# A change to a kernel

A Trainium2 kernel in raw Bass. Each change is traced through the code before it is run; then its result is given, and at the end why.

## The inputs

From the reference program:

~~~python
D_MODEL = 2048
BATCH = 1
SEQ = 512
DEPTH = 1
CHUNK = 64
WINDOW = 128
WINDOW_CHUNKS = WINDOW // CHUNK
ROPE_THETA = 10000.0
EPS = 1e-6
Q_BLOCK = 128
MASK_VALUE = -1e30
A_HEADS = 16
A_KV_HEADS = 2
A_HEAD_DIM = 64
A_WIDTH = A_HEADS * A_HEAD_DIM
B_HEADS = 8
B_Q_LORA = 512
B_KV_LORA = 256
B_NOPE = 128
B_ROPE = 64
B_V = 128
B_WIDTH = B_HEADS * B_V
MIX_WIDTH = A_WIDTH + B_WIDTH
A_Q_COLS = A_WIDTH
A_K_COLS = A_KV_HEADS * A_HEAD_DIM
A_V_COLS = A_KV_HEADS * A_HEAD_DIM
A_G_COLS = A_WIDTH
B_CQ_COLS = B_Q_LORA
B_CKV_COLS = B_KV_LORA
B_KR_COLS = B_ROPE
B_G_COLS = B_WIDTH
IN_COLS = A_Q_COLS + A_K_COLS + A_V_COLS + A_G_COLS + B_CQ_COLS + B_CKV_COLS + B_KR_COLS + B_G_COLS
kernel_name = "hybrid_swa_sink_mla_gated_block"
_drawn_inputs = setup_inputs
def setup_inputs(seed: int = 0) -> dict:
    key = jax.random.key(seed)
    ks = jax.random.split(key, 10)
    f32 = jnp.float32
    x = jax.random.normal(ks[0], (BATCH, SEQ, D_MODEL), f32)
    norm_in_w = 1.0 + 0.02 * jax.random.normal(ks[1], (D_MODEL,), f32)
    w_in = jax.random.normal(ks[2], (D_MODEL, IN_COLS), f32) * D_MODEL ** -0.5
    sinks_a = jax.random.normal(ks[3], (A_HEADS,), f32)
    q_a_norm_w = 1.0 + 0.02 * jax.random.normal(ks[4], (B_Q_LORA,), f32)
    w_q_b = jax.random.normal(ks[5], (B_Q_LORA, B_HEADS * (B_NOPE + B_ROPE)), f32) * B_Q_LORA ** -0.5
    kv_a_norm_w = 1.0 + 0.02 * jax.random.normal(ks[6], (B_KV_LORA,), f32)
    w_kv_b = jax.random.normal(ks[7], (B_KV_LORA, B_HEADS * (B_NOPE + B_V)), f32) * B_KV_LORA ** -0.5
    w_out = jax.random.normal(ks[8], (MIX_WIDTH, D_MODEL), f32) * MIX_WIDTH ** -0.5
    final_norm_w = 1.0 + 0.02 * jax.random.normal(ks[9], (D_MODEL,), f32)
    return {"x": x, "norm_in_w": norm_in_w, "w_in": w_in, "sinks_a": sinks_a,
            "q_a_norm_w": q_a_norm_w, "w_q_b": w_q_b, "kv_a_norm_w": kv_a_norm_w,
            "w_kv_b": w_kv_b, "w_out": w_out, "final_norm_w": final_norm_w}
def setup_inputs(seed=0):
    import zlib
    import numpy as np
    out = dict(_drawn_inputs(seed))
    spreads = {}
    factors = {'norm_in_w': 8.0,
     'sinks_a': 8.0,
     'q_a_norm_w': 8.0,
     'kv_a_norm_w': 8.0,
     'final_norm_w': 2.786}
    for name, (base, spread) in spreads.items():
        noise = np.random.default_rng([zlib.crc32(name.encode()), seed]).standard_normal(out[name].shape)
        drawn = base * np.exp(spread * noise) if base else spread * noise
        out[name] = __import__('jax').numpy.asarray(drawn.astype(out[name].dtype))
    for name, factor in factors.items():
        out[name] = (out[name] * factor).astype(out[name].dtype)
    return out
~~~

## The kernel

This version passes the check below. Parts that the changes do not touch are left out, as marked.

~~~python
from contextlib import ExitStack
import concourse.bass as bass
import numpy as np
from concourse import mybir
ALU = mybir.AluOpType
ACT = mybir.ActivationFunctionType
AX = mybir.AxisListType
F32 = mybir.dt.float32
F32R = mybir.dt.float32r
BF16 = mybir.dt.bfloat16
P = 128
D_MODEL, SEQ = 2048, 512
# ... lines 13 to 19 left out
B_SCALE = (B_NOPE + B_ROPE) ** -0.5
K_IN = D_MODEL // P
TOK = SEQ // P
# ... lines 23 to 26 left out
CE = 1024
# ... lines 28 to 36 left out
WO0 = PB0 + 12
CHUNKS = WO0 + 32
RAW, HL = 2, 4
# ... lines 40 to 46 left out
A_QUADS, A_CHUNKS = 4, SEQ // CHUNK
# ... lines 48 to 69 left out
def build(nc, w_stream, x_t, x_nat, gains, final_w, tables, out):
    with ExitStack() as ctx:
        def sem(name):
            return ctx.enter_context(nc.semaphore(name))
# ... lines 74 to 86 left out
        KB = 1024
# ... lines 88 to 94 left out
        w_raw = at("w_raw", [P, RAW, CE], F32, region(RAW * CE * 4))
        w_hi = at("w_hi", [P, HL, CE], F32R, region(HL * CE * 4))
        w_lo = at("w_lo", [P, HL, CE], F32R, region(HL * CE * 4))
# ... lines 98 to 113 left out
        fin = at("fin", [P, TOK, 3], F32, region(48))
# ... lines 115 to 124 left out
        fw = at("fw", [P, D_MODEL], F32, r_ckv)
# ... lines 126 to 135 left out
        xs = at("xs", [P, 2, CE], F32, r4)
        sq = at("sq", [P, 2, CE], F32, r4 + 8 * KB)
        sq_hi = at("sq_hi", [P, SEQ], F32R, r4 + 10 * KB)
        sq_lo = at("sq_lo", [P, SEQ], F32R, r4 + 12 * KB)
        acc = at("acc", [P, CE], F32, r4 + 16 * KB)
# ... lines 141 to 161 left out
        mx_hi = [at(f"mx_hi{j}", [P, 2, SEQ], F32R, o) for j, o in enumerate(m_at)]
        mx_lo = [at(f"mx_lo{j}", [P, 2, SEQ], F32R, o + 4 * KB) for j, o in enumerate(m_at)]
        y = at("y", [P, TOK, D_MODEL], F32, r4)
        junk = at("junk", [P, SEQ], F32, r4 + 32 * KB)
        y_gained = at("y_gained", [P, SEQ], F32, r4 + 34 * KB)
        fin_t = at("fin_t", [P, 4], F32, region(16))
        low_scores = at("low_scores", [P, P], F32, region(512))
        HALF = SEQ // 2
        assert place[0] <= nc.sbuf_usable_end, place[0]
        xs_at = [xs[:, 0, :], xs[:, 1, :]] + [mixed[:, 2 * i:2 * i + 2, :].rearrange("p a b -> p (a b)") for i in range(2)]
        sq_at = [acc[:, :], sq[:, 0, :], sq[:, 1, :]] + [mixed[:, 2 * i:2 * i + 2, :].rearrange("p a b -> p (a b)") for i in range(2, 7)]
        B = [bank(f"bank{i}") for i in range(8)]
        def turned(w):
            u, n = w % 8, P * (w % 4 + 1)
            return B[T_BANK[u]][:, 0:n]
        w_landed = [sem(f"w_landed{i}") for i in range(RAW)]
        w_hi_ready, w_lo_ready, w_used = sem("w_hi_ready"), sem("w_lo_ready"), sem("w_used")
        x_landed = [sem(f"x_landed{i}") for i in range(XS)]
        second_landed, w_first, k0_low = sem("second_landed"), sem("w_first"), sem("k0_low")
        x_first, x_hi_ready, x_lo_ready, x_squared, x_summed = sem("x_first"), sem("x_hi_ready"), sem("x_lo_ready"), sem("x_squared"), sem("x_summed")
        gains_landed, tables_landed, rot_landed = sem("gains_landed"), sem("tables_landed"), sem("rot_landed")
        fold_landed, kr_folded = sem("fold_landed"), sem("kr_folded")
        y0_landed, y_landed = sem("y0_landed"), sem("y_landed")
        consts_set = sem("consts_set")
        norm_hi, norm_sum, norm_total, norm_root, norm_recip = sem("norm_hi"), sem("norm_sum"), sem("norm_total"), sem("norm_root"), sem("norm_recip")
        proj_done, proj_evac, gate_evac = sem("proj_done"), sem("proj_evac"), sem("gate_evac")
        rotated, lat_scaled, lat_hi, lat_lo = sem("rotated"), sem("lat_scaled"), sem("lat_hi"), sem("lat_lo")
        v_turned, v_kept, squares = sem("v_turned"), sem("v_kept"), sem("squares")
        a_zeroed, a_q_hi, a_q_lo, a_kv_hi, a_kv_lo = sem("a_zeroed"), sem("a_q_hi"), sem("a_q_lo"), sem("a_kv_hi"), sem("a_kv_lo")
        a_scores, a_summed, a_max, a_shift, a_exp, a_recip, a_probs = sem("a_scores"), sem("a_summed"), sem("a_max"), sem("a_shift"), sem("a_exp"), sem("a_recip"), sem("a_probs")
        a_low = sem("a_low")
        a_turned, a_pt_hi, a_pt_lo, a_pv, a_out = sem("a_turned"), sem("a_pt_hi"), sem("a_pt_lo"), sem("a_pv"), sem("a_out")
        gate_silu, gated = sem("gate_silu"), sem("gated")
        cqs_split, b_hi, b_lo = sem("cqs_split"), sem("b_hi"), sem("b_lo")
        b_rot_evac, b_rot, b_rot_hi, b_rot_lo = sem("b_rot_evac"), sem("b_rot"), sem("b_rot_hi"), sem("b_rot_lo")
        b_low_kept = sem("b_low_kept")
# ... lines 198 to 204 stand in the diff
        def _(sp):
            sp.dma_start(xs_at[0], w_stream[0, :, :]).then_inc(w_landed[0], 16)
            sp.dma_start(xs_at[1], x_t[0, :, :]).then_inc(second_landed, 16)
            for j in range(1, 8):
                if j == RAW:
                    sp.wait_ge(k0_low, 1)
                elif j > RAW:
                    sp.wait_ge(w_lo_ready, j - 1)
                sp.dma_start(w_raw[:, j % RAW, :], w_stream[j, :, :]).then_inc(w_landed[j % RAW], 16)
                if j >= XS - 1:
                    sp.wait_ge(x_lo_ready, max(1, j - XS + 1))
                    sp.wait_ge(x_squared, max(1, j - XS + 1))
                sp.dma_start(xs_at[(j + 1) % XS], x_t[j, :, :]).then_inc(x_landed[(j + 1) % XS], 16)
            with sp.Fori(0, (CHUNKS - 8) // RAW) as i:
                for s in range(RAW):
                    sp.wait_ge(w_lo_ready, RAW * i + (7 + s))
                    sp.dma_start(w_raw[:, s, :], w_stream[bass.ds(RAW * i + (8 + s), 1), :, :].rearrange("a p c -> (a p) c"))\
                        .then_inc(w_landed[s], 16)
            for t in range(TOK - 1):
                sp.wait_ge(o_scaled_act, t + 1)
                sp.dma_start(out[0, P * t:P * t + P, 0:CE], y[:, t, 0:CE]).then_inc(stored, 16)
                sp.wait_ge(o_scaled, t + 1)
                sp.dma_start(out[0, P * t:P * t + P, CE:], y[:, t, CE:]).then_inc(stored, 16)
            sp.wait_ge(o_scaled, TOK)
            sp.dma_start(out[0, P * 3:, 3 * SEQ:], y[:, 3, 3 * SEQ:]).then_inc(stored, 16)
            sp.wait_ge(o_scaled_act, TOK)
            sp.dma_start(out[0, P * 3:, 0:SEQ], y[:, 3, 0:SEQ]).then_inc(stored, 16)
            sp.wait_ge(o_scaled, TOK + 1)
            sp.dma_start(out[0, P * 3:, CE:3 * SEQ], y[:, 3, CE:3 * SEQ]).then_inc(stored, 16)
            sp.wait_ge(stored, 16 * (2 * TOK + 2))
        @block.gpsimd
        def _(pool):
            def low_part(c, s):
                pool.wait_ge(w_hi_ready, c + 1)
                pool.tensor_tensor(w_lo[:, s % HL, :], w_raw[:, s % RAW, :], w_hi[:, s % HL, :].bitcast(F32), ALU.subtract)\
                    .then_inc(w_lo_ready, 1)
            def b_tile_low(p, j):
                n, par = 6 * p + SPLIT[j], p % 2
                pool.wait_ge(b_hi, n + 1)
                src = b_tmp[:, n % 2, :]
                if j in (1, 2):
                    dst, hi = vb_lo[par][:, 2 * j - 2:2 * j, :], vb_hi[par][:, 2 * j - 2:2 * j, :]
                    src = src.rearrange("p (a b) -> p a b", a=2)
                else:
                    dst, hi = (kn_lo, kn_hi) if j in (0, 3) else (qn_lo, qn_hi)
                    dst, hi = dst[par][:, j in (3, 6), :], hi[par][:, j in (3, 6), :]
                pool.tensor_tensor(dst, src, hi.bitcast(F32), ALU.subtract).then_inc(b_lo, 1)
            def mixed_low(j):
                pool.wait_ge(m_hi, j + 1)
                if j == 6:
                    pool.wait_ge(b_lo, 6 * PAIRS)
                pool.tensor_tensor(mx_lo[j][:, :, :], mixed[:, 2 * j:2 * j + 2, :], mx_hi[j][:, :, :].bitcast(F32), ALU.subtract)\
                    .then_inc(m_lo_pool, 1)
            b_head = PB0 + AHEAD + 2
            pool.wait_ge(w_lo_ready, 8)
            with pool.Fori(8 // HL, KR0 // HL) as i:
                for s in range(HL):
                    low_part(HL * i + s, s)
            for c in range(KR0 // HL * HL, KR0):
                low_part(c, c)
            for c in range(KR0, KR0 + 2):
                own = w_hi[:, c % HL, :].rearrange("p (k c) -> p k c", k=8)[:, :, 64:]
# ... lines 267 to 269 left out
            assert (KR0 + 2) % HL == 0
            with pool.Fori((KR0 + 2) // HL, b_head // HL) as i:
                for s in range(HL):
                    low_part(HL * i + s, s)
            for c in range(b_head // HL * HL, b_head):
                low_part(c, c)
            for ct in range(2):
                pool.wait_ge(gate_silu, 12 + ct + 1)
                pool.wait_ge(a_out, 12 + 5)
                pool.tensor_tensor(mixed[:, 6 + ct, :], mixed[:, 6 + ct, :], gate_tmp[:, ct, :], ALU.mult).then_inc(gated, 1)
            for p in range(PAIRS):
                for f in range(len(B_PIECES)):
                    if p < PAIRS - 1 and f == B_ROTARY_SUM:
                        pool.wait_ge(b_rot_evac, p + 2)
                        pool.tensor_tensor(t3[:, :], t1[:, :], t2[:, :], ALU.add).then_inc(b_rot, 1)
# ... lines 285 to 294 left out
            head = WO0 + 8
            for c in range(WO0 + 4 + AHEAD, head):
                low_part(c, c)
            with pool.Fori(0, 3) as n:
                for s in range(8):
                    low_part(8 * n + (head + s), head + s)
                    if s == 4:
                        pool.wait_ge(y_landed, 16 * 4)
                        for t in range(TOK):
                            pool.wait_ge(o_squared, 4 * n + (t + 2))
                            cols = bass.ds(SEQ * n, SEQ)
                            pool.tensor_tensor(y[:, t, cols], y[:, t, cols], fw[:, cols], ALU.mult).then_inc(o_gained, 1)
        @block.scalar
        def _(act):
            def high_part(c, s):
                act.wait_ge(w_landed[s % RAW], 8 * (c - s % RAW) + 16)
                if not isinstance(c, int) or c >= HL:
                    act.wait_ge(w_used, c - (HL - 1))
                act.activation(w_hi[:, s % HL, :], w_raw[:, s % RAW, :], ACT.Copy).then_inc(w_hi_ready, 1)
            def x_high(j):
                q = (j + 1) % XS
                act.wait_ge(x_landed[q], 16 * ((j + 1) // XS + (q >= 2)))
                for h in range(2):
                    k = 2 * j + h
                    ins = act.activation(x_hi[:, k, :], xs_at[q][:, SEQ * h:SEQ * h + SEQ], ACT.Copy, scale=g_in[:, k:k + 1])
                ins.then_inc(x_hi_ready, 1)
            def x_square(j):
                if j == 0:
                    act.activation(sq_at[0].rearrange("p (a b) -> p a b", a=2), xs[:, :, SEQ:], ACT.Square).then_inc(x_squared, 1)
                else:
                    act.activation(sq_at[j], xs_at[(j + 1) % XS], ACT.Square).then_inc(x_squared, 1)
# ... lines 326 to 331 left out
            for u in range(2):
                half = slice(SEQ // 2 * u, SEQ // 2 * u + SEQ // 2)
                act.activation(w_hi[:, 0, half], xs[:, 0, half], ACT.Copy).then_inc(w_first, 1)
            act.wait_ge(second_landed, 16)
            act.activation(w_hi[:, 0, SEQ:], xs[:, 1, 0:SEQ], ACT.Copy).then_inc(w_hi_ready, 1)
            act.wait_ge(gains_landed, 16)
            act.activation(x_hi[:, 1, :], xs[:, 1, SEQ:], ACT.Copy, scale=g_in[:, 1:2]).then_inc(x_hi_ready, 1)
# ... lines 339 to 346 left out
            def root(n, total, width):
                act.wait_ge(norm_total, n)
                act.wait_ge(consts_set, 2)
                act.activation(t2[:, :], total, ACT.Sqrt, bias=eps[:, :], scale=1.0 / width).then_inc(norm_root, 1)
# ... lines 351 to 357 left out
            def a_split_q(t):
                act.wait_ge(a_scores, 4 * t)
                for e in range(2):
                    h = slice(64 * e, 64 * e + 64)
                    act.activation(qs[h, :, :, e, :], mixed[h, 2 * t:2 * t + 2, :].rearrange("p m (c q) -> p m c q", q=CHUNK), ACT.Copy)\
                        .then_inc(a_q_hi, 1)
            for c in range(GT0):
# ... lines 365 to 376 left out
                if c == CQ0:
                    root(1, B[7][:, :], D_MODEL)
                if c == QA0:
                    act.wait_ge(proj_evac, T_KR)
                    act.activation(sq[:, 0, :], ckv[:, :, :].rearrange("p a b -> p (a b)"), ACT.Square).then_inc(squares, 1)
                    act.activation(sq[:, 1, :], cq[:, 0:2, :].rearrange("p a b -> p (a b)"), ACT.Square).then_inc(squares, 1)
                    act.wait_ge(norm_sum, 1)
                    act.activation(acc[:, :], cq[:, 2:4, :].rearrange("p a b -> p (a b)"), ACT.Square).then_inc(squares, 1)
# ... lines 385 to 390 left out
            def a_exps(t, u):
                slot = u % 2
                act.wait_ge(a_shift, A_QUADS * t + u + 1)
                st = st_a[:, slot, :, :]
                for k in range(4):
                    act.activation(B[4][:, P * k:P * k + P], pa[:, slot, k, :], ACT.Exp,
                                   bias=st[:, 1, k:k + 1], scale=A_SCALE, accum_out=st[:, 3, k:k + 1])
# ... lines 398 to 437 left out
            def b_rotary_high(p, h):
                own = slice(64 * h, 64 * h + 64)
                act.wait_ge(b_rot, p + 1)
                act.activation(qr[p % 2][own, h, :], t3[own, :], ACT.Copy, scale=B_SCALE).then_inc(b_rot_hi, 1)
            def b_tile_high(p, j):
                idx, n = PB_TILES * p + TILE_POS[j], 6 * p + SPLIT[j]
                par, bk = p % 2, B[idx % 4]
                scale = B_SCALE if j >= 5 else 1.0
                act.wait_ge(proj_done, T_PB + idx + 1)
                if p > 0:
                    act.wait_ge(b_lo, n - 1)
                    act.activation(b_tmp[:, n % 2, :], bk[:, :], ACT.Copy, scale=scale)
# ... lines 450 to 453 left out
                act.activation(dst, src, ACT.Copy, scale=scale).then_inc(b_hi, 1)
            def b_expo(w):
# ... lines 456 to 465 left out
                act.activation(B[4 + u % 2][:, 0:n], B[4 + u % 2][:, 0:n], ACT.Exp, bias=st_b[:, u % 4, 0:1], scale=-1.0,
# ... lines 467 to 474 left out
            def mixed_high(j):
# ... lines 476 to 487 left out
                act.activation(mx_hi[j][:, :, :], mixed[:, 2 * j:2 * j + 2, :], ACT.Copy).then_inc(m_hi, 1)
# ... lines 489 to 533 left out
                    .then_inc(y0_landed if n == 0 else y_landed, 16)
            act.dma_start(fw[:, :], final_w[:, :]).then_inc(y_landed, 16)
            mixed_high(7)
            def out_squares(n):
                for t in range(TOK):
                    act.wait_ge(o_evac, 4 * n + (t + 5))
                    act.wait_ge(o_squared, 4 * n + (t + 1))
                    act.activation(junk[:, :], y[:, t, bass.ds(SEQ * n, SEQ)], ACT.Square, accum_out=sumsq[:, t, bass.ds(n, 1)]).then_inc(o_squared, 1)
            act.sem_inc(o_squared, 1)
            for s in range(4, 8):
                c = WO0 + AHEAD + s
                high_part(c, c)
            out_squares(0)
            with act.Fori(1, 3) as n:
                for s in range(8):
                    high_part(8 * n + (WO0 + AHEAD + s), WO0 + AHEAD + s)
                out_squares(n)
            for s in range(8 - AHEAD):
                c = WO0 + 24 + AHEAD + s
                high_part(c, c)
            for t in range(TOK - 1):
                act.wait_ge(o_evac, 12 + t + 5)
                act.wait_ge(o_squared, 12 + t + 1)
                act.activation(junk[:, :], y[:, t, 3 * SEQ:], ACT.Square, accum_out=sumsq[:, t, 3:4]).then_inc(o_squared, 1)
                act.wait_ge(o_sum, t + 1)
                act.activation(fin[:, t, 1:2], fin[:, t, 0:1], ACT.Sqrt, bias=eps[:, :], scale=1.0 / D_MODEL).then_inc(o_root, 1)
                act.wait_ge(o_recip, t + 1)
# ... lines 561 to 569 stand in the diff
            act.activation(fin[:, 3, 1:2], fin_t[:, 1:2], ACT.Sqrt, bias=fin_t[:, 3:4]).then_inc(o_root, 1)
            act.wait_ge(o_recip, 4)
            act.wait_ge(o_gained, 12)
            for h in range(2):
                ys = y[:, 3, SEQ * h:SEQ * h + SEQ]
                act.activation(ys, ys, ACT.Copy, scale=fin[:, 3, 2:3]).then_inc(o_scaled_act, 1)
            act.wait_ge(o_scaled_act, 5)
            act.dma_start(out[0, P * 3:, SEQ:CE], y[:, 3, SEQ:CE]).then_inc(stored, 16)
        @block.vector
        def _(dve):
            dve.memset(ones[:, :], 1.0).then_inc(consts_set, 1)
            dve.memset(eps[:, :], EPS).then_inc(consts_set, 1)
            dve.memset(v_t[:, 0:CHUNK], 0.0)
            dve.sem_inc(a_pt_lo, 1)
            dve.sem_inc(a_out, 1)
            dve.sem_inc(b_pt_lo, 1)
            dve.sem_inc(b_out, 1)
            dve.sem_inc(o_evac, 4)
            dve.wait_ge(gains_landed, 16)
            dve.tensor_scalar(neg_sinks[:, :], sinks, -1.0, None, ALU.mult).then_inc(consts_set, 1)
            def w_low(c):
                dve.wait_ge(w_hi_ready, c + 1)
                dve.tensor_tensor(w_lo[:, c % HL, :], w_raw[:, c % RAW, :], w_hi[:, c % HL, :].bitcast(F32), ALU.subtract).then_inc(w_lo_ready, 1)
            def x_sum(i):
                dve.wait_ge(x_squared, i + 1)
                if i >= 2:
                    dve.wait_ge(x_summed, i - 1)
                dve.tensor_tensor(acc[:, :], acc[:, :], sq_at[i], ALU.add).then_inc(x_summed, 1)
            def x_low(k, raw):
                return dve.scalar_tensor_tensor(out=x_lo[:, k, :], in0=raw, scalar=g_in[:, k:k + 1], op0=ALU.mult,
                                                in1=x_hi[:, k, :].bitcast(F32), op1=ALU.subtract)
            dve.wait_ge(w_landed[0], 16)
            for u in range(2):
                half = slice(SEQ // 2 * u, SEQ // 2 * u + SEQ // 2)
                dve.tensor_scalar(x_hi[:, 0, half], xs[:, 0, SEQ + SEQ // 2 * u:SEQ + SEQ // 2 * u + SEQ // 2], g_in[:, 0:1], None, ALU.mult)\
                    .then_inc(x_first, 1)
            dve.wait_ge(w_first, 2)
            dve.tensor_tensor(w_lo[:, 0, 0:SEQ], xs[:, 0, 0:SEQ], w_hi[:, 0, 0:SEQ].bitcast(F32), ALU.subtract).then_inc(k0_low, 1)
# ... lines 608 to 610 left out
            dve.tensor_tensor(w_lo[:, 0, SEQ:], xs[:, 1, 0:SEQ], w_hi[:, 0, SEQ:].bitcast(F32), ALU.subtract).then_inc(w_lo_ready, 1)
# ... lines 612 to 630 left out
            dve.tensor_tensor(t1[:, :], acc[:, 0:SEQ], acc[:, SEQ:CE], ALU.add).then_inc(norm_hi, 1)
# ... lines 632 to 635 left out
            dve.tensor_tensor(cos_r[:, :], cos_r[:, :], rstd[:, :], ALU.mult)
            dve.tensor_tensor(sin_r[:, :], sin_r[:, :], rstd[:, :], ALU.mult).then_inc(consts_set, 1)
            dve.wait_ge(consts_set, 4)
            def rotate_terms(src, cos, sin, count, evac=proj_evac):
                dve.tensor_tensor(t1[:, :], src[:, :], cos[:, :], ALU.mult)
                for q in range(4):
                    o = q ^ 1
                    ins = dve.tensor_tensor(t2[32 * q:32 * q + 32, :], src[32 * o:32 * o + 32, :], sin[32 * q:32 * q + 32, :], ALU.mult)
# ... lines 644 to 647 left out
            for g in range(A_KV_HEADS):
                for h in range(2):
                    ins = dve.tensor_tensor(k_dup[64 * h:64 * h + 64, g, :], t1[64 * g:64 * g + 64, :], t2[64 * g:64 * g + 64, :], ALU.add)
            ins.then_inc(rotated, 1)
            dve.wait_ge(proj_done, 2)
            dve.tensor_tensor(v_t[:, CHUNK:], B[1][:, :], rstd[:, :], ALU.mult).then_inc(proj_evac, 1)
            for j in range(CKV_T):
                dve.wait_ge(proj_done, 3 + j)
                dve.tensor_tensor(ckv[:, j, :], B[2 + j][:, :], rstd[:, :], ALU.mult).then_inc(proj_evac, 1)
            for j in range(CQ_T):
                dve.wait_ge(proj_done, T_CQ + 1 + j)
                dve.tensor_tensor(cq[:, j, :], B[4 + j][:, :], rstd[:, :], ALU.mult).then_inc(proj_evac, 1)
            dve.wait_ge(squares, 3)
            dve.tensor_tensor(t3[:, :], sq[:, 0, 0:SEQ], sq[:, 0, SEQ:CE], ALU.add).then_inc(norm_hi, 1)
            halves(t3[:, :], t1_r, t2_r, 2).then_inc(norm_sum, 1)
            dve.tensor_tensor(sq[:, 1, :], sq[:, 1, :], acc[:, :], ALU.add).then_inc(squares, 1)
            dve.wait_ge(squares, 4)
            dve.wait_ge(norm_sum, 2)
            dve.tensor_tensor(sq[:, 0, 0:SEQ], sq[:, 1, 0:SEQ], sq[:, 1, SEQ:CE], ALU.add).then_inc(norm_hi, 1)
# ... lines 667 to 670 left out
            for j in range(CKV_T):
                ins = dve.scalar_tensor_tensor(out=ckv[:, j, :], in0=ckv[:, j, :], scalar=g_kv[:, j:j + 1], op0=ALU.mult,
                                               in1=t3[:, :], op1=ALU.mult)
# ... lines 674 to 678 left out
            for j in range(CQ_T):
                ins = dve.scalar_tensor_tensor(out=cq[:, j, :], in0=cq[:, j, :], scalar=g_q[:, j:j + 1], op0=ALU.mult,
                                               in1=t3[:, :], op1=ALU.mult)
# ... lines 682 to 692 left out
            dve.tensor_tensor(t3[:, :], t1[:, :], t2[:, :], ALU.add).then_inc(norm_hi, 1)
# ... lines 694 to 705 left out
            def turn_queries(m):
# ... lines 707 to 709 left out
                dve.tensor_tensor(mixed[:, m, :], t1[:, :], t2[:, :], ALU.add).then_inc(rotated, 1)
            def a_maxima(t, u):
                slot, n = u % 2, A_QUADS * t + u
                st = st_a[:, slot, :, :]
# ... lines 714 to 717 left out
                if u == 0:
                    dve.memset(pa[:, slot, 0:2, 0:CHUNK], MASK_VALUE)
                for c in range(2):
                    skip = unseen if c == 0 else 0
                    by_part = B[4 + c][:, :].rearrange("p (l m b) -> p m b l", l=2, m=2)
                    ins = dve.reduce_sum(pa[:, slot, 2 * c:2 * c + 2, skip:], by_part[:, :, skip:, :], AX.X)
                ins.then_inc(a_summed, 1)
                dve.wait_ge(a_summed, n + 1)
                dve.reduce_max(st[:, 0, :], pa[:, slot, :, :], AX.X).then_inc(a_max, 1)
                dve.wait_ge(a_max, 2 * n + 1)
                dve.scalar_tensor_tensor(out=st[:, 1, :], in0=st[:, 0, :], scalar=-A_SCALE, op0=ALU.mult,
                                         in1=neg_sinks[:, of_quad], op1=ALU.min).then_inc(a_max, 1)
                dve.wait_ge(a_max, 2 * n + 2)
                dve.tensor_tensor(st[:, 2, :], st[:, 1, :], sinks[:, of_quad], ALU.add).then_inc(a_shift, 1)
            def a_normalise(t, u):
                slot, n = u % 2, A_QUADS * t + u
                st = st_a[:, slot, :, :]
                dve.wait_ge(a_exp, n + 1)
                dve.tensor_tensor(st[:, 5, :], st[:, 3, :], st[:, 4, :], ALU.add).then_inc(a_recip, 1)
# ... lines 737 to 739 left out
                dve.tensor_tensor(pa[:, slot, :, :], B[4][:, :].rearrange("p (a b) -> p a b", a=4), st[:, 5, :].unsqueeze(2).to_broadcast([P, 4, P]), ALU.mult)\
# ... lines 741 to 744 left out
            def a_take(t, i):
                dve.wait_ge(a_low, A_QUADS * t + i + 1)
                by_head = B[7][:, :].rearrange("p (c m e q) -> p e m c q", c=2, m=2, e=2)
                for e in range(2):
                    h = slice(64 * e, 64 * e + 64)
                    out_e = mixed[h, bass.ds(2 * t, 2), P * i:P * i + P].rearrange("p m (c q) -> p m c q", c=2)
                    ins = dve.tensor_tensor(out_e, by_head[h, e], o_low[h, :, :, :], ALU.add)
# ... lines 752 to 760 left out
            def a_split_q(t):
                for e in range(2):
                    h, o = slice(64 * e, 64 * e + 64), slice(64 - 64 * e, 128 - 64 * e)
# ... lines 764 to 767 left out
            def gate(t):
                for ct in range(2):
                    dve.wait_ge(gate_silu, 4 * t + ct + 1)
                    dve.wait_ge(a_out, 4 * t + 5)
                    dve.tensor_tensor(mixed[:, 2 * t + ct, :], mixed[:, 2 * t + ct, :], gate_tmp[:, ct, :], ALU.mult).then_inc(gated, 1)
# ... lines 773 to 778 left out
            for t in range(4):
# ... lines 780 to 803 left out
                for ct in range(4):
# ... lines 805 to 808 left out
                    dve.tensor_tensor(dst, B[ct][:, :], rstd[:, :], ALU.mult).then_inc(gate_evac, 1)
                    if ct == 1:
                        a_take(t, AT_PV[t][16])
            def b_rotary(p, part):
# ... lines 813 to 818 left out
                if part < 4:
                    o = part ^ 1
                    dve.tensor_tensor(t2[32 * part:32 * part + 32, :], bk[32 * o:32 * o + 32, :], sin_b[own][32 * part:32 * part + 32, :], ALU.mult)
                elif part == 4:
                    dve.tensor_tensor(t1[:, :], bk[:, :], cos_b[own][:, :], ALU.mult).then_inc(b_rot_evac, 1)
                else:
                    dve.wait_ge(b_rot_evac, 1)
                    dve.tensor_tensor(t3[:, :], t1[:, :], t2[:, :], ALU.add).then_inc(b_rot, 1)
            def b_tile_low(j):
                par, bk = 0, B[TILE_POS[j] % 4]
                dve.wait_ge(b_hi, SPLIT[j] + 1)
                if j >= 5:
                    hi, lo = qn_hi[0][:, j - 5, :], qn_lo[0][:, j - 5, :]
                    dve.scalar_tensor_tensor(out=lo, in0=bk[:, :], scalar=B_SCALE, op0=ALU.mult, in1=hi.bitcast(F32), op1=ALU.subtract)\
# ... lines 833 to 839 left out
            def b_rotary_low(p, h):
                own, other = slice(64 * h, 64 * h + 64), slice(64 - 64 * h, 128 - 64 * h)
                dve.wait_ge(b_rot_hi, 2 * p + h + 1)
                dve.scalar_tensor_tensor(out=qr[p % 2][other, h, :], in0=t3[own, :], scalar=B_SCALE, op0=ALU.mult,
                                         in1=qr[p % 2][own, h, :].bitcast(F32), op1=ALU.subtract).then_inc(b_rot_lo, 1)
            def b_maxima(w):
# ... lines 846 to 852 left out
                dve.tensor_tensor_reduce(sc, sc, added, -1.0, 3e38, ALU.add, ALU.min, st_b[:, u % 4, 0:1]).then_inc(b_max, 1)
            def b_normalise(w):
# ... lines 855 to 860 left out
                dve.tensor_scalar(pb[:, u % 4, 0:n], B[4 + u % 2][:, 0:n], st_b[:, u % 4, 3:4], None, ALU.mult).then_inc(b_probs, 1)
# ... lines 862 to 866 left out
            def b_take(head):
                dve.wait_ge(b_pv, head + 2)
                m = mixed[:, A_TILES + head, :]
                dve.tensor_tensor(m, B[7][:, :], m, ALU.mult).then_inc(b_out, 1)
# ... lines 871 to 926 left out
                    for part in behind:
                        b_rotary(p + 1, part)
                    behind = ()
            b_take(B_HEADS - 1)
            dve.wait_ge(m_hi, 8)
            dve.tensor_tensor(mx_lo[7][:, :, :], mixed[:, 14:16, :], mx_hi[7][:, :, :].bitcast(F32), ALU.subtract).then_inc(m_lo, 1)
            dve.wait_ge(y0_landed, 16)
            def residual(n, t):
                dve.wait_ge(o_done, 4 * n + (t + 1))
                ys = y[:, t, bass.ds(SEQ * n, SEQ)]
                dve.tensor_tensor(ys, B[t][:, :], ys, ALU.add).then_inc(o_evac, 1)
            for t in range(TOK):
                residual(0, t)
            dve.wait_ge(y_landed, 64)
            with dve.Fori(1, 3) as n:
                for t in range(TOK):
                    residual(n, t)
            for t in range(TOK - 1):
                residual(3, t)
                dve.wait_ge(o_squared, 12 + t + 2)
                dve.reduce_sum(fin[:, t, 0:1], sumsq[:, t, :], AX.X).then_inc(o_sum, 1)
                dve.wait_ge(o_root, t + 1)
                dve.reciprocal(fin[:, t, 2:3], fin[:, t, 1:2]).then_inc(o_recip, 1)
                dve.wait_ge(o_recip, t + 1)
                ys = y[:, t, 3 * SEQ:]
                dve.scalar_tensor_tensor(out=ys, in0=ys, scalar=fin[:, t, 2:3], op0=ALU.mult, in1=fw[:, 3 * SEQ:], op1=ALU.mult)
# ... lines 953 to 973 stand in the diff
            dve.wait_ge(o_total, 3)
            dve.tensor_scalar(y[:, 3, 3 * SEQ:], y_gained[:, :], fin[:, 3, 2:3], None, ALU.mult).then_inc(o_scaled, 1)
            dve.wait_ge(o_gained, 12)
            ys = y[:, 3, CE:3 * SEQ]
            dve.tensor_scalar(ys, ys, fin[:, 3, 2:3], None, ALU.mult).then_inc(o_scaled, 1)
        @block.tensor
        def _(pe):
            def three(dst, ah, al, bh, bl, start, stop, frees_chunk=False):
                ins = pe.matmul(dst, ah, bh, start=start, stop=False)
                if frees_chunk:
                    ins.then_inc(w_used, int(frees_chunk))
                pe.matmul(dst, al, bh, start=False, stop=False)
                return pe.matmul(dst, ah, bl, start=False, stop=stop)
            def columns(s, banks, tiles, ks, frees_chunk, width=SEQ):
                for ct in tiles:
                    for n, k in enumerate(ks):
                        o = width * n + P * ct
                        ins = three(B[banks[ct]][:, :], w_hi[:, s % HL, o:o + P], w_lo[:, s % HL, o:o + P],
                                    x_hi[:, k, :], x_lo[:, k, :], k == 0, k == K_IN - 1, frees_chunk and ct == tiles[0] and n == 0)
                    if ks[-1] == K_IN - 1:
                        ins.then_inc(proj_done, 1)
            def rotary_key(half):
                for n in range(8):
                    k, both = 8 * half + n, w_hi[:, (KR0 + half) % HL, P * n:P * n + P]
                    ins = pe.matmul(B[4][:, :], both, x_hi[:, k, :], start=k == 0, stop=False)
                    if n == 0:
                        ins.then_inc(w_used, 1)
                    ins = pe.matmul(B[4][:, :], both, x_lo[:, k, :], start=False, stop=k == K_IN - 1)
                if half == 1:
                    ins.then_inc(proj_done, 1)
            pe.sem_inc(a_turned, 2)
            pe.sem_inc(a_pv, 1)
            pe.sem_inc(b_turned, 4)
            pe.sem_inc(b_pv, 1)
# ... lines 1008 to 1012 left out
            for ct in range(4):
                if ct % 2 == 0:
                    pe.wait_ge(w_first, ct // 2 + 1)
                for u in range(2):
                    half = slice(SEQ // 2 * u, SEQ // 2 * u + SEQ // 2)
                    pe.wait_ge(x_first, u + 1)
                    pe.matmul(B[ct][:, half], w_hi[:, 0, P * ct:P * ct + P], x_hi[:, 0, half], start=u == 0, stop=False)
            pe.wait_ge(k0_low, 1)
            for ct in range(4):
                pe.matmul(B[ct][:, :], w_lo[:, 0, P * ct:P * ct + P], x_hi[:, 0, :], start=False, stop=False)
            pe.wait_ge(k0_low, 2)
            for ct in range(4):
                pe.matmul(B[ct][:, :], w_hi[:, 0, P * ct:P * ct + P], x_lo[:, 0, :], start=False, stop=False)
            for c, k_tiles in ((0, (1,)), (1, (2, 3))):
                pe.wait_ge(w_hi_ready, c + 1)
                pe.wait_ge(x_hi_ready, c + 1)
                for k in k_tiles:
                    for ct in range(4):
                        o = SEQ * (k % 2) + P * ct
                        ins = pe.matmul(B[ct][:, :], w_hi[:, c, o:o + P], x_hi[:, k, :], start=False, stop=False)
# ... lines 1033 to 1035 left out
                for k in k_tiles:
                    for ct in range(4):
                        o = SEQ * (k % 2) + P * ct
                        pe.matmul(B[ct][:, :], w_lo[:, c, o:o + P], x_hi[:, k, :], start=False, stop=False)
                pe.wait_ge(x_lo_ready, c + 1)
                for k in k_tiles:
                    for ct in range(4):
                        o = SEQ * (k % 2) + P * ct
                        pe.matmul(B[ct][:, :], w_hi[:, c, o:o + P], x_lo[:, k, :], start=False, stop=False)
# ... lines 1045 to 1061 left out
            for s in range(QA_LAST):
                first = s < 8
# ... lines 1064 to 1070 left out
                for ct in range(4):
# ... lines 1072 to 1083 left out
                    columns(c, (0, 1, 2, 3) if first else (4, 5, 6, 7), (ct,), (2 * (s % 8), 2 * (s % 8) + 1), ct == 0)
# ... lines 1085 to 1101 left out
            def a_score(t, u):
# ... lines 1103 to 1106 left out
                for c in range(2):
                    keys = slice(CHUNK * (2 * u + c), CHUNK * (2 * u + c) + P)
# ... lines 1109 to 1113 left out
            def a_transpose(t, u):
                slot = u % 2
# ... lines 1116 to 1119 left out
                for k in range(4):
                    ins = pe.transpose(B[6][:, P * k:P * k + P], pa[:, slot, k, :], ident[:, :])
                ins.then_inc(a_turned, 1)
            def a_product(t, i):
# ... lines 1124 to 1129 left out
                for c in range(2):
                    v, of_chunk = va[:, 2 * i + c, :, :].rearrange("p a b -> p (a b)"), slice(2 * P * c, 2 * P * c + 2 * P)
# ... lines 1132 to 1165 left out
            def b_project(p, j, ks):
# ... lines 1167 to 1169 left out
                slot = c % HL
# ... lines 1171 to 1174 left out
                if j in (1, 2):
                    for tt in range(2):
                        tok = 2 * (j - 1) + tt
                        for k in ks:
                            o = 256 * k
                            ins = three(bk[:, 256 * tt:256 * tt + 256], ckv_hi[:, k, P * tok:P * tok + P], ckv_lo[:, k, P * tok:P * tok + P],
                                        w_hi[:, slot, o:o + 256], w_lo[:, slot, o:o + 256], k == 0, k == CKV_T - 1,
                                        2 if j == 1 and tt == 0 and k == 0 else 0)
                else:
                    rhs_hi, rhs_lo = (ckv_hi, ckv_lo) if j < 4 else (cqs_hi, cqs_lo)
                    step = P if j == 4 else 2 * P
                    for k in ks:
# ... lines 1187 to 1189 left out
                        ins = three(bk[:, :], w_hi[:, slot, o:o + P], w_lo[:, slot, o:o + P], rhs_hi[:, k, :], rhs_lo[:, k, :],
# ... lines 1191 to 1193 left out
            def b_score(w):
# ... lines 1195 to 1202 left out
                q = slice(P * i, P * i + P)
# ... lines 1204 to 1211 left out
                three(dst, qn_hi[par][:, h, q], qn_lo[par][:, h, q], kn_hi[par][:, h, 0:n], kn_lo[par][:, h, 0:n], False, True).then_inc(b_scores, 1)
            def b_transpose(w):
                pe.wait_ge(b_probs, w + 1)
                if T_BANK[w % 8] == 7:
                    pe.wait_ge(b_out, w // 4 + 1)
                    pe.wait_ge(a_out, 17)
                elif w > 0 and T_BANK[(w - 1) % 8] != 6:
                    pe.wait_ge(b_pt_lo, w)
                else:
                    pe.wait_ge(b_pt_lo, w + 1)
                for kt in range(w % 4 + 1):
                    ins = pe.transpose(turned(w)[:, P * kt:P * kt + P], pb[:, w % 4, P * kt:P * kt + P], ident[:, :])
                ins.then_inc(b_turned, 1)
            def b_product(head):
                h, par = head % 2, head // 2 % 2
                pe.wait_ge(b_pt_lo, 4 * head + 5)
                pe.wait_ge(b_out, head + 1)
                if head % 2 == 0:
                    pe.wait_ge(b_lo, 6 * (head // 2) + 6)
                for kt in range(TOK):
                    v = slice(P * h, P * h + P)
                    ins = three(B[7][:, P * kt:SEQ], vb_hi[par][:, kt, v], vb_lo[par][:, kt, v],
                                ptb_hi[:, kt, P * kt:SEQ], ptb_lo[:, kt, P * kt:SEQ], kt == 0, kt == TOK - 1)
                ins.then_inc(b_pv, 1)
            def mixed_split(s):
                if s < 7:
# ... lines 1238 to 1250 stand in the diff
            for p in range(PAIRS):
                f = 0
                for step in B_STEPS:
                    if step[0] == "S":
                        b_score(8 * p + int(step[1]))
                    elif step[0] == "T":
                        b_transpose(8 * p + int(step[1]))
                    elif step == "V0":
                        b_product(2 * p)
                    elif step == "L":
                        if p > 0:
                            b_product(2 * p - 1)
                    else:
                        if p < PAIRS - 1:
                            for j, ks in B_PIECES[f]:
                                b_project(p + 1, j, ks)
                        else:
                            done = sum(OUT_PIECES[:f])
                            for piece in range(done, done + OUT_PIECES[f]):
                                s, t = divmod(piece, 4)
                                if t == 0:
                                    pe.wait_ge(w_lo_ready, WO0 + s + 1)
                                    mixed_split(s)
                                if s == 0:
                                    bank_free(PB_TILES * PAIRS + t)
                                out_rows(0, s, t, t == 0)
                        f += 1
            b_product(B_HEADS - 1)
            def out_chunks(n, chunks):
                for s in chunks:
                    pe.wait_ge(w_lo_ready, 8 * n + (WO0 + s + 1))
                    mixed_split(s)
                    for t in range(TOK):
                        if s == 0:
                            pe.wait_ge(o_evac, 4 * n + (t + 1))
                        out_rows(n, s, t, t == 0)
            out_chunks(0, range(4, 8))
            with pe.Fori(1, 3) as n:
                out_chunks(n, range(8))
            out_chunks(3, range(4))
            for t in range(TOK):
# ... lines 1292 to 1304 stand in the diff
        return np.concatenate(parts, axis=1)
    def chunked(w, ks):
        k, c = w.shape
        return w.reshape(k // (P * ks), ks, P, c).transpose(0, 2, 1, 3).reshape(-1, P, ks * c)
    a_w, kv_w = A_HEADS * A_DIM, A_KV_HEADS * A_DIM
    o = np.cumsum([0, a_w, kv_w, kv_w, a_w, Q_LORA, KV_LORA, B_ROPE, B_HEADS * B_V])
    a_q, a_k, a_v, a_g, b_cq, b_ckv, b_kr, b_g = (w_in[:, o[i]:o[i + 1]] for i in range(8))
    first_q = chunked(a_q[:, 0:SEQ], 2)
    stream = [chunked(cols(a_k, a_v, b_ckv), 2), chunked(b_cq, 2), first_q[:KR_AT], chunked(cols(b_kr, b_kr), 8), first_q[KR_AT:],
              chunked(a_q[:, SEQ:], 2)]
    for t in range(4):
        c = slice(2 * P * t, 2 * P * t + 2 * P)
        stream.append(chunked(cols(a_g[:, c], b_g[:, c]), 2))
    q = w_q_b.reshape(Q_LORA, B_HEADS, B_NOPE + B_ROPE)
    kv = w_kv_b.reshape(KV_LORA, B_HEADS, B_NOPE + B_V)
    pad = np.zeros((1, P, CE // 2), w_q_b.dtype)
    for p in range(B_HEADS // 2):
        h = slice(2 * p, 2 * p + 2)
        kn = chunked(kv[:, h, :B_NOPE].reshape(KV_LORA, -1), 2)
        v = chunked(kv[:, h, B_NOPE:].reshape(KV_LORA, -1), 2)
        qn = chunked(q[:, h, :B_NOPE].reshape(Q_LORA, -1), 4)
        qr = chunked(q[:, h, B_NOPE:].reshape(Q_LORA, -1), 4)
        stream += [np.concatenate([qr, kn], axis=2), qn, np.concatenate([v, pad], axis=2)]
    for n in range(4):
        stream.append(chunked(w_out[:, SEQ * n:SEQ * n + SEQ], 2))
    stream = np.concatenate(stream, axis=0)
    assert stream.shape == (CHUNKS, P, CE)
# ... lines 1332 to 1342 left out
def kernel(x, norm_in_w, w_in, sinks_a, q_a_norm_w, w_q_b, kv_a_norm_w, w_kv_b, w_out, final_norm_w):
# ... lines 1344 to 1347 left out
    arrays = {
        "w_stream": laid_out_weights(w_in, w_q_b, w_kv_b, w_out),
        "x_t": np.ascontiguousarray(x[0].T.reshape(8, 2, P, SEQ).transpose(0, 2, 1, 3).reshape(8, P, CE)),
# ... lines 1351 to 1354 left out
        "final_w": np.ascontiguousarray(np.broadcast_to(final_norm_w[None, :], (P, D_MODEL))),
# ... lines 1356 to 1362 left out
    args.append(nc.dram_tensor("out", (1, SEQ, D_MODEL), F32, kind="ExternalOutput").ap())
# ... lines 1364 to 1366 left out
~~~

## The check

Each version is built for the chip and then run in the instruction-level simulator with its race detector on. The run must end, and the outputs must be finite and agree with the reference within bounds. A version can fail by a data race, a semaphore race, a deadlock, NaN or inf, wrong values, a read of memory that it has not written, or a refusal by the build. The simulator fills memory that was never written with NaN and refuses most reads of bytes that still belong to an earlier tile. The race detector takes semaphore waits and drains, with what follows from them, as order. Queue order serves between TensorE's matmuls and transposes, except in the row-tile case below; on another engine it does not order a compute instruction's write after an earlier compute instruction's read, whatever the distance. It also counts as data races, when nothing orders them, two engines on one PSUM bank and 32-partition quadrant, reads included; two matmuls from different row tiles of one tiling mode into one bank and quadrant; and two Pool instructions in which different Q7 cores both read or both write the same 16 partitions, the cores being counted from each operand's start partition. A wait on an engine's compute instruction covers its earlier compute instructions. Most reads of SBUF or PSUM bytes last written under another tensor's name are refused, padding included.

## Change 1, to the kernel above

~~~diff
--- before.py
+++ after.py
@@ -198,7 +198,7 @@
         b_mask, b_scores, b_max, b_exp, b_recip, b_probs = sem("b_mask"), sem("b_scores"), sem("b_max"), sem("b_exp"), sem("b_recip"), sem("b_probs")
         b_turned, b_pt_hi, b_pt_lo, b_pv, b_out = sem("b_turned"), sem("b_pt_hi"), sem("b_pt_lo"), sem("b_pv"), sem("b_out")
         m_hi, m_lo, m_lo_pool = sem("m_hi"), sem("m_lo"), sem("m_lo_pool")
-        o_done, o_evac, o_squared, o_gained, o_sum, o_total, o_root = sem("o_done"), sem("o_evac"), sem("o_squared"), sem("o_gained"), sem("o_sum"), sem("o_total"), sem("o_root")
+        o_done, o_evac, o_squared, o_gained, o_sum, o_total, o_root, o_preset = sem("o_done"), sem("o_evac"), sem("o_squared"), sem("o_gained"), sem("o_sum"), sem("o_total"), sem("o_root"), sem("o_preset")
         o_recip, o_scaled, o_scaled_act, stored = sem("o_recip"), sem("o_scaled"), sem("o_scaled_act"), sem("stored")
         block = ctx.enter_context(nc.Block())
         @block.sync
@@ -561,9 +561,12 @@
                 act.wait_ge(o_gained, 8 + t + 1)
                 act.activation(y[:, t, 0:CE], y[:, t, 0:CE], ACT.Copy, scale=fin[:, t, 2:3]).then_inc(o_scaled_act, 1)
             for h in range(2):
-                act.wait_ge(o_evac, 12 + 3 + 5 + h)
+                if h == 0:
+                    act.wait_ge(o_evac, 12 + 3 + 5)
+                else:
+                    act.wait_ge(o_done, 19)
                 act.wait_ge(o_squared, 12 + 3 + 1 + h)
-                act.activation(junk[:, 0:HALF], y[:, 3, 3 * SEQ + HALF * h:3 * SEQ + HALF * h + HALF], ACT.Square, scale=D_MODEL ** -0.5,
+                act.activation(junk[:, 0:HALF], B[5][:, 0:HALF] if h else y[:, 3, 3 * SEQ:3 * SEQ + HALF], ACT.Square, scale=D_MODEL ** -0.5,
                                accum_out=fin_t[:, h:h + 1]).then_inc(o_squared, 1)
             act.wait_ge(o_squared, 12 + 3 + 3)
             act.wait_ge(o_sum, 5)
@@ -953,21 +956,23 @@
                 dve.wait_ge(o_gained, 12)
                 ys = y[:, t, 2 * SEQ:3 * SEQ]
                 dve.tensor_scalar(ys, ys, fin[:, t, 2:3], None, ALU.mult).then_inc(o_scaled, 1)
+            first, second = slice(3 * SEQ, 3 * SEQ + HALF), slice(3 * SEQ + HALF, D_MODEL)
+            dve.wait_ge(o_done, 17)
+            dve.tensor_tensor(B[5][:, 0:HALF], B[3][:, HALF:], y[:, 3, second], ALU.add).then_inc(o_preset, 1)
+            dve.tensor_tensor(y[:, 3, first], B[3][:, 0:HALF], y[:, 3, first], ALU.add).then_inc(o_preset, 1)
             dve.reduce_sum(fin[:, 3, 0:1], sumsq[:, 3, 0:3], AX.X).then_inc(o_total, 1)
+            dve.wait_ge(o_preset, 2)
+            dve.wait_ge(o_done, 18)
+            dve.tensor_tensor(y[:, 3, first], B[4][:, 0:HALF], y[:, 3, first], ALU.add).then_inc(o_evac, 1)
             dve.wait_ge(o_total, 1)
             dve.tensor_scalar(fin_t[:, 2:3], fin[:, 3, 0:1], 1.0 / D_MODEL, EPS, ALU.mult, ALU.add).then_inc(o_sum, 1)
-            dve.wait_ge(o_done, 16)
-            ys, first, second = y[:, 3, 3 * SEQ:], slice(3 * SEQ, 3 * SEQ + HALF), slice(3 * SEQ + HALF, D_MODEL)
-            dve.tensor_tensor(ys, B[3][:, :], ys, ALU.add).then_inc(o_evac, 1)
             dve.wait_ge(o_evac, 12 + 3 + 5)
             dve.tensor_tensor(y_gained[:, 0:HALF], y[:, 3, first], fw[:, first], ALU.mult).then_inc(o_total, 1)
             dve.wait_ge(o_squared, 12 + 3 + 2)
             dve.wait_ge(o_sum, 4)
             dve.tensor_tensor(fin_t[:, 3:4], fin_t[:, 0:1], fin_t[:, 2:3], ALU.add).then_inc(o_sum, 1)
-            dve.wait_ge(o_done, 17)
-            dve.tensor_tensor(y[:, 3, second], B[4][:, 0:HALF], y[:, 3, second], ALU.add).then_inc(o_evac, 1)
-            dve.wait_ge(o_evac, 12 + 3 + 6)
-            dve.tensor_tensor(y_gained[:, HALF:], y[:, 3, second], fw[:, second], ALU.mult).then_inc(o_total, 1)
+            dve.wait_ge(o_done, 19)
+            dve.tensor_tensor(y_gained[:, HALF:], B[5][:, 0:HALF], fw[:, second], ALU.mult).then_inc(o_total, 1)
             dve.wait_ge(o_root, 4)
             dve.reciprocal(fin[:, 3, 2:3], fin[:, 3, 1:2]).then_inc(o_recip, 1)
             dve.wait_ge(o_recip, 4)
@@ -1238,13 +1243,13 @@
                     pe.wait_ge(m_lo_pool, s + 1)
                 else:
                     pe.wait_ge(m_lo, 1)
-            def out_rows(n, s, t, frees_chunk):
+            def out_rows(n, s, t, frees_chunk, last_full=False):
                 slot = (WO0 + s) % HL
                 for kk in range(2):
                     ins = three(B[t][:, :], mx_hi[s][:, kk, P * t:P * t + P], mx_lo[s][:, kk, P * t:P * t + P],
                                 w_hi[:, slot, SEQ * kk:SEQ * kk + SEQ], w_lo[:, slot, SEQ * kk:SEQ * kk + SEQ],
-                                s == 0 and kk == 0, s == 7 and kk == 1, frees_chunk and kk == 0)
-                if s == 7:
+                                s == 0 and kk == 0, (s == 7 or last_full) and kk == 1, frees_chunk and kk == 0)
+                if s == 7 or last_full:
                     ins.then_inc(o_done, 1)
             for j in TILE_ORDER:
                 b_project(0, j, (0, 1) if j < 4 else (0, 1, 2, 3))
@@ -1292,13 +1297,16 @@
                 for s in range(4, 8 if t < 3 else 6):
                     if t == 0:
                         pe.wait_ge(w_lo_ready, WO0 + 24 + s + 1)
-                    out_rows(3, s, t, t == 0 and s == 4)
+                    out_rows(3, s, t, t == 0 and s == 4, t == 3 and s == 5)
+            pe.matmul(B[5][:, 0:HALF], mx_hi[6][:, 0, P * 3:], w_hi[:, (WO0 + 6) % HL, HALF:SEQ], start=True, stop=False).then_inc(o_done, 1)
             for h in range(2):
+                if h == 1:
+                    pe.wait_ge(o_preset, 1)
                 for kk in range(4):
                     s, slot = 6 + kk // 2, (WO0 + 6 + kk // 2) % HL
                     o = SEQ * (kk % 2) + HALF * h
-                    ins = three(B[3 + h][:, 0:HALF], mx_hi[s][:, kk % 2, P * 3:], mx_lo[s][:, kk % 2, P * 3:],
-                                w_hi[:, slot, o:o + HALF], w_lo[:, slot, o:o + HALF], h == 1 and kk == 0, kk == 3)
+                    ins = three(B[4 + h][:, 0:HALF], mx_hi[s][:, kk % 2, P * 3:], mx_lo[s][:, kk % 2, P * 3:],
+                                w_hi[:, slot, o:o + HALF], w_lo[:, slot, o:o + HALF], h == 0 and kk == 0, kk == 3)
                 ins.then_inc(o_done, 1)
 def laid_out_weights(w_in, w_q_b, w_kv_b, w_out):
     def cols(*parts):
~~~

### Trace

1. The diff, hunk by hunk.
- Semaphores: `o_preset` is added.
- ACT tail: the h=1 half waits for `o_done` 19 in place of `o_evac` 21. Its Square reads `B[5][:, 0:HALF]` in place of `y`.
- DVE tail: two presets are added, one from `B[3][:, HALF:]` into `B[5]`, one from `B[3][:, 0:HALF]` into `y`. `B[4]` is added into the first half. The gained second half reads `B[5]`. The waits and `o_evac` increments move.
- `out_rows`: `last_full` closes the group early and increments `o_done`.
- PE tail: one extra start matmul goes into `B[5]`. The final halves go to `B[4]` and `B[5]`, and h=1 waits for `o_preset` 1.

2. `o_done` by hand. Blocks n=0,1,2 give 12. In block 3, t=0,1,2 reach s=7 and give 13, 14, 15. For t=3 the loop is s=4,5, and `t == 3 and s == 5` gives 16. The extra matmul gives 17, h=0 gives 18, h=1 gives 19. Only PE increments it, in order. DVE waits for 17, 18, 19 and ACT for 19, so every value is reached.

3. Are the weights present for the extra matmul? It reads `w_hi[:, (WO0 + 6) % HL, HALF:SEQ]` and `mx_hi[6]`. At t=0 PE already ran `pe.wait_ge(w_lo_ready, WO0 + 24 + s + 1)` up to s=7, so chunk WO0+30 is split. `mx_hi[6]` was waited for in earlier blocks by `mixed_split`. The operands have shapes [128,128] and [128,256], giving 256 fp32 columns inside one bank. This is legal.

4. Does the seed in `B[5]` survive? The extra matmul has `start=True`, so it clears the bank's bits and sets those of columns 0:256 on all four quadrants. DVE then overwrites the data with B[3] second half plus residual. The Trainium skill's PSUM page says VectorE writes leave the bits alone and a later matmul without the first flag adds where they are set. For h=1, `h == 0 and kk == 0` is False for all four kk, so twelve matmuls accumulate onto the seed. The partial product of the extra matmul is overwritten, so nothing is counted twice. The values are right.

5. Ordering of that seed. DVE waits for `o_done` 17 before writing `B[5]`, so the extra matmul is complete. PE waits for `o_preset` 1 before h=1, so the seed has landed. Between them PE works in `B[4]` while DVE uses banks 3 and 5. The second preset reads `B[3]`, which PE no longer touches after 16. No bank is shared there.

6. Earlier users of banks 4 and 5. The scores and exponentials of `b_expo` and the reads of `b_normalise` are in `B[4 + u % 2]`. `b_transpose(w)` waits for `b_probs` w+1, the last being w=31, so those accesses precede the final PE code. h=0 begins `B[4]` with start at kk=0, so no old data enters.

7. First half in `y`. DVE writes `y[:, 3, first]` from `B[3]` (`o_preset` 2), waits for `o_preset` 2 and `o_done` 18, then adds `B[4]` and increments `o_evac`. PE is then in `B[5]`. `o_evac`: 4 at the start, 12 from blocks 0 to 2, 3 from t=0..2 of block 3, so 19, then 20. ACT h=0 and the first `y_gained` both wait for 20. The former value 21 has no waiter left, since PE asks for at most 16.

8. Other counts. `o_total`: reduce 1, first gained half 2, second 3, and the output scaling waits for 3. `o_sum`: 3 from the rows, 4 from `fin_t[:, 2:3]`, 5 from the sum, and ACT waits for 5. `o_squared` stands at 16 after t=2 (1+12+3). Half h=0 waits for 16 and makes 17, and h=1 waits for 17 and makes 18. DVE's `o_squared` 17 is met by h=0, which needs only `o_evac` 20. There is no cycle: PE h=1 needs `o_preset` 1, which needs only `o_done` 17.

9. The early reduce reads `sumsq[:, 3, 0:3]`, last written by ACT at n=2. At t=2 DVE waited for `o_squared` 16, which covers it. The moved read is safe.

10. Final readers of `B[5]`. ACT h=1 waits for `o_done` 19 and `o_squared` 17, then reads `B[5][:, 0:HALF]` on 128 partitions. DVE runs `dve.wait_ge(o_done, 19)` and then `dve.tensor_tensor(y_gained[:, HALF:], B[5][:, 0:HALF], fw[:, second], ALU.mult)`, also on 128 partitions. Does anything put one after the other?
- From ACT to DVE: the last DVE wait on `o_squared` before the read is for 17, the increment of h=0. The h=1 Square makes 18, which DVE does not await before this read. `o_root` 4 is awaited only afterwards.
- From DVE to ACT: the DVE read increments `o_total` to 3, and ACT has no wait on `o_total` in the tail. ACT waits for `o_sum` 5 only after its h=1 Square, and `o_sum` 5 is made before the DVE read.
- `o_done` 19 releases both at once.
So neither is ordered, and they share one bank and all four quadrants. The PSUM page counts a ScalarE read beside a VectorE read on one bank and quadrant as a collision, with wrong data for the readers. The stated check counts reads too. Before the change these two read `y` in SBUF, where two reads do no harm.

11. Remaining places. Each DVE instruction has one PSUM input, and the PSUM output is fp32. `y[:, 3, second]` keeps its old residual, but the output scaling writes it from `y_gained`, whose second half comes from `B[5]`. ACT's `scale=D_MODEL ** -0.5` squares give the mean share, as for h=0. The junk rewrite follows the `o_squared` 17 wait. These hold.

12. Weighing. The arithmetic, the written-bits and the counts appear sound, and no hang or build refusal is seen. The fault is the unordered pair of PSUM reads on bank 5 by ScalarE and VectorE, both released by `o_done` 19. All lines that decide it are printed. The forecast is a data race of the bank-conflict kind.

Verdict before the run: it fails with a data race (chance of passing: 4 in 100).

### Result

The version failed with a data race.

~~~text
PsumBankConflict: PSUM bank conflict (core 0): Activation READ(bank5) and the earlier DVE READ(bank5) both use PSUM bank 5, partitions 0-31, and nothing orders them: the earlier instruction is DVE instruction #599 and engine Activation is only synchronized with DVE instructions through #595.
Prior Instruction I-2717 : DVE TensorTensor wait:S[o_done]>=19 out=[dt.float32@y_gained_140_set+256:[[512, 128], [1, 256]]] in=[dt.float32@bank5_set:[[512, 128], [1, 256]], dt.float32@fw_84_set+1792:[[2048, 128], [1, 256]]] op=AluOpType.mult  update:S[o_total]++1
Current Instruction I-1548 : ACT Activation wait:S[o_squared]>=17 out=[dt.float32@junk_139_set:[[512, 128], [1, 256]], dt.float32@fin_t_141_set+1:[[4, 128], [1, 1]]] in=[dt.float32@bank5_set:[[512, 128], [1, 256]], 0, 0.02209708691207961, 0] func=ActivationFunctionType.Square  update:S[o_squared]++1
~~~

## Trying a fix

Step 10 found this pair: the message's Activation is the h=1 Square reading `bank5`, the earlier DVE TensorTensor #599 is the second-half `y_gained` multiply, and synchronization through #595 falls short of it. The repair must order the two reads; `o_squared` 18 already marks the Square's completion.

~~~diff
--- before.py
+++ after.py
@@ -973,4 +973,5 @@
             dve.tensor_tensor(fin_t[:, 3:4], fin_t[:, 0:1], fin_t[:, 2:3], ALU.add).then_inc(o_sum, 1)
             dve.wait_ge(o_done, 19)
+            dve.wait_ge(o_squared, 12 + 3 + 3)
             dve.tensor_tensor(y_gained[:, HALF:], B[5][:, 0:HALF], fw[:, second], ALU.mult).then_inc(o_total, 1)
             dve.wait_ge(o_root, 4)
~~~

The DVE multiply now follows the h=1 Square, so bank 5 has one reader at a time. No cycle arises: the Square needs `o_done` 19 and `o_squared` 17, and `o_sum` 5 is made before the new wait. Count 18 is the last `o_squared` increment and ACT already awaits it. The remaining risk is a value or ordering fault elsewhere in the seeded accumulation that the first stop hid; it appears small. Chance of passing: 90 in 100.

The patched version passed the check.

The run confirms that the added wait removes the bank 5 pair and that the hidden risk the forecast named did not show; the patched version was not run on a chip. It cures the fault and keeps the seed and both presets. It gives up the overlap of the h=1 Square with the second `y_gained` multiply. `dve.wait_ge(o_done, 19)` is now redundant, since the Square itself waits for it. No other printed place needs the same mend.

## Why change 1 failed

The deciding rule, in the stated check and on the Trainium skill's PSUM page, is that two engines on one bank and quadrant must be ordered, reads included. Before the change both reads were of `y` in SBUF, where two unordered reads do no harm. A chip would be harmed too when the reads overlap: the page measured ScalarE-read with VectorE-read on one bank and quadrant as `PSUM_COLLISION`, readers mostly getting wrong data.

On a chip. This kernel: not run.

The trace in hindsight. The forecast before the run was right. Step 10 decided it, testing both directions and finding `o_done` 19 the common release. Recounted: `o_done` 12, 15, 16, 17, 18, 19; `o_evac` 4+12+3 = 19, then 20; `o_squared` 16, 17, 18; `o_sum` 5; twelve matmuls on the seed. Step 6 did not have `T_BANK` printed, so whether transposes also used banks 4 or 5 was open there. Step 9 calls the reduce early and moved, but the diff leaves its line in place and puts the two presets in front of it; the finding that its read is safe holds. The patched version keeps the `B[5]` seed, the `o_preset` waits and this reduce, so its pass supports the findings of steps 2 to 9 under the simulator.

To carry over. When a change moves operands that two engines read from SBUF into one PSUM bank and 32-partition quadrant, check that a wait, or what follows from waits, puts one engine's read after the other's; a shared wait on the producing matmul orders neither.
